# A change to a kernel

A Trainium2 kernel in Tile. Each change is traced through the code before it is run; then its result is given, and at the end why.

## The inputs

From the reference program:

~~~python
D_MODEL = 1024
BATCH = 1
SEQ = 256
DEPTH = 2
GRID_W = 64
CTX_LEN = 256
EPS = 1e-6
ROPE_BASE = 10000.0
Q_BLOCK = 128
MLA_HEADS = 8
MLA_Q_RANK = 256
MLA_KV_RANK = 256
MLA_NOPE = 64
MLA_ROPE = 32
MLA_V = 64
MLA_SCALE = (MLA_NOPE + MLA_ROPE) ** -0.5
DIFF_HEADS = 4
DIFF_DH = 64
SWA_HEADS = 8
SWA_KV_HEADS = 2
SWA_DH = 64
WINDOW = 128
SWA_BLOCK = WINDOW
D_FF = -(-8 * D_MODEL // (3 * 256)) * 256
N_BRANCH = 3
BRANCH_A = MLA_HEADS * MLA_V
BRANCH_B = DIFF_HEADS * 2 * DIFF_DH
BRANCH_C = SWA_HEADS * SWA_DH
KV_SPLITS = (MLA_KV_RANK, MLA_ROPE, 2 * DIFF_HEADS * DIFF_DH, DIFF_HEADS * 2 * DIFF_DH,
             SWA_KV_HEADS * SWA_DH, SWA_KV_HEADS * SWA_DH)
Q_SPLITS = (MLA_Q_RANK, 2 * DIFF_HEADS * DIFF_DH, SWA_HEADS * SWA_DH, N_BRANCH * D_MODEL)
KV_WIDTH = sum(KV_SPLITS)
IN_WIDTH = KV_WIDTH + sum(Q_SPLITS)
kernel_name = 'hybrid_mla_diff_swa_prefix_dit'
_drawn_inputs = setup_inputs
def setup_inputs(seed: int = 0) -> dict:
    key = jax.random.key(seed)
    ks = iter(jax.random.split(key, 32))
    L, D = DEPTH, D_MODEL
    def nrm(shape, std=1.0):
        return jax.random.normal(next(ks), shape, jnp.float32) * std
    def w(shape, fan_in, gain=1.0):
        return nrm(shape, gain * fan_in ** -0.5)
    def gain_vec(shape):
        return 1.0 + nrm(shape, 0.05)
    return {
        'x': nrm((BATCH, SEQ, D)),
        'c': nrm((BATCH, D)),
        'ctx': nrm((BATCH, CTX_LEN, D)),
        'c_ctx': nrm((D,)),
        'w_ada': w((L, D, 6 * D), D, 0.5),
        'b_ada': nrm((L, 6 * D), 0.05),
        'attn_pre_norm': gain_vec((L, D)),
        'attn_post_norm': gain_vec((L, D)),
        'ffn_pre_norm': gain_vec((L, D)),
        'ffn_post_norm': gain_vec((L, D)),
        'w_in': w((L, D, IN_WIDTH), D),
        'mla_q_norm': gain_vec((L, MLA_Q_RANK)),
        'w_uq': w((L, MLA_Q_RANK, MLA_HEADS * (MLA_NOPE + MLA_ROPE)), MLA_Q_RANK),
        'mla_kv_norm': gain_vec((L, MLA_KV_RANK)),
        'w_ukv': w((L, MLA_KV_RANK, MLA_HEADS * (MLA_NOPE + MLA_V)), MLA_KV_RANK),
        'diff_lambda': nrm((L, 4, DIFF_DH), 0.1),
        'diff_norm': gain_vec((L, 2 * DIFF_DH)),
        'swa_sink': nrm((L, SWA_HEADS), 0.5),
        'w_branch_a': w((L, BRANCH_A, D), BRANCH_A),
        'w_branch_b': w((L, BRANCH_B, D), BRANCH_B),
        'w_branch_c': w((L, BRANCH_C, D), BRANCH_C),
        'w_o': w((L, D, D), D),
        'w_gate_up': w((L, D, 2 * D_FF), D),
        'w_down': w((L, D_FF, D), D_FF),
    }
def setup_inputs(seed=0):
    import zlib
    import numpy as np
    out = dict(_drawn_inputs(seed))
    spreads = {}
    factors = {'ffn_post_norm': 2.788,
     'mla_q_norm': 8.0,
     'mla_kv_norm': 7.331,
     'diff_lambda': 6.965,
     'swa_sink': 200.0,
     'diff_norm': 8.0,
     'w_branch_c': 3.836}
    for name, (base, spread) in spreads.items():
        noise = np.random.default_rng([zlib.crc32(name.encode()), seed]).standard_normal(out[name].shape)
        drawn = base * np.exp(spread * noise) if base else spread * noise
        out[name] = jnp.asarray(drawn.astype(out[name].dtype))
    for name, factor in factors.items():
        out[name] = (out[name] * factor).astype(out[name].dtype)
    return out
~~~

## The kernel

This version passes the check below. Parts that the changes do not touch are left out, as marked.

~~~python
import math
from contextlib import ExitStack
import numpy as np
import concourse.bass as bass
import concourse.tile as tile
from concourse import mybir
from concourse._compat import with_exitstack
F32 = mybir.dt.float32
F32R = mybir.dt.float32r
BF16 = mybir.dt.bfloat16
AF = mybir.ActivationFunctionType
ALU = mybir.AluOpType
# ... lines 13 to 15 left out
P = 128
D = 1024
KD = D // P
# ... lines 19 to 27 left out
O_CKV, O_KR, O_DK, O_DV, O_SK, O_SV = 0, 256, 288, 800, 1312, 1440
# ... lines 29 to 67 left out
def trunk(ctx: ExitStack, tc: tile.TileContext, x, c, cx, c_ctx, w_ada, b_ada, attn_pre, attn_post,
          ffn_pre, ffn_post, w_in, q_norm, w_uq, kv_norm, w_ukv, diff_lambda, diff_norm, swa_sink,
          w_ba, w_bb, w_bc, w_o, w_gu, w_dn, const_a, const_b, out):
    nc = tc.nc
    cp = ctx.enter_context(tc.tile_pool(name="cp", bufs=1))
    wp = ctx.enter_context(tc.tile_pool(name="wp", bufs=2))
    bp = ctx.enter_context(tc.tile_pool(name="bp", bufs=1))
    sp = ctx.enter_context(tc.tile_pool(name="sp", bufs=2))
# ... lines 76 to 82 stand in the diff
        return bp.tile(shape, dt, tag="s8", bufs=11, name=name)
    def small(shape, name, bufs=3, dt=F32):
        return sp.tile(shape, dt, tag=name, bufs=bufs, name=name)
    def work():
        return sp.tile([P, 512], F32, tag="w2", bufs=7, name="work")
    ca = cp.tile([P, CA], F32, name="ca")
    nc.sync.dma_start(ca, const_a)
    ident, sel_f = ca[:, 0:128], ca[:, 128:130]
    vc = work()[:16, :P]
    nc.scalar.dma_start(vc[0:8], c.rearrange("o (t p) -> (o t) p", p=P))
    nc.scalar.dma_start(vc[8:16], c_ctx.rearrange("(t p) -> t p", p=P))
    vr = work()[:64, :P]
    nc.vector.memset(vr, 0.0)
    VAP, VFP, VQ, VKV, VDN = 0, 16, 32, 36, 40
    br = work()[:96, :P]
    nc.scalar.dma_start(br, b_ada.rearrange("l (t p) -> (l t) p", p=P))
# ... lines 99 to 107 left out
    def split_into(hi, lo, src, scale=None):
        if scale is None:
            nc.scalar.copy(hi, src)
# ... lines 111 to 116 left out
    def W(src, k, n, scale=None, keep=False, pieces=None, regroup=None):
        return {"src": pieces or [src], "k": k, "n": n, "scale": scale, "keep": keep, "regroup": regroup}
    def add(blocks, compute, tag=""):
        u = Unit(blocks, compute, tag)
        units.append(u)
        for b in blocks:
            b["unit"] = u
            flat.append(b)
    def do_load(b):
        r = wp.tile([P, 1024], F32, tag="raw", bufs=NRAW, name="raw")
# ... lines 127 to 132 left out
    def do_split(b):
# ... lines 134 to 136 left out
        else:
            hl = wp.tile([P, 2, 1024], F32R, tag="hl", bufs=NHL, name="hl")
        b["parts"] = [hl[:, i, :k * n].rearrange("p (k n) -> p k n", k=k) for i in range(2)]
        raw = b.pop("raw")
# ... lines 141 to 146 left out
        for o, c0, c1 in ((0, 0, m), (g * m, m, e)):
            hi, lo = (w[:, :, o:o + g * (c1 - c0)].rearrange("p k (g e) -> p k g e", g=g) for w in b["parts"])
            split_into(hi, lo, rv[:, :, :, c0:c1])
# ... lines 150 to 186 left out
    def flush():
        if fill["D"] is not None:
            for _ in fill["D"]:
                pass
        fill.update(D=None, acc=0.0)
    def start_fill(gen, rate):
        flush()
        fill.update(D=gen, n=rate, acc=0.0)
    def drive(n, side=None, ratio=1.0, at=()):
        acc, t, at = 0.0, 0.0, list(at)
        for _ in range(n):
            for cost in run_unit():
                fillers(cost)
                acc += cost * ratio
# ... lines 201 to 203 left out
                while side is not None and acc > 0:
# ... lines 205 to 207 left out
                    else:
                        acc -= v
        for _, f in at:
            f()
        if side is not None:
            for _ in side:
                pass
    def mm3(ps, a, b, asl, bsl, ks, first=True, last=True):
        for i, k in enumerate(ks):
            st, en = first and i == 0, last and i == len(ks) - 1
            nc.tensor.matmul(ps, lhsT=asl(a[0], k), rhs=bsl(b[0], k), start=st, stop=False)
            nc.tensor.matmul(ps, lhsT=asl(a[0], k), rhs=bsl(b[1], k), start=False, stop=False)
            nc.tensor.matmul(ps, lhsT=asl(a[1], k), rhs=bsl(b[0], k), start=False, stop=en)
            n = 1
            for s in ps.shape[1:]:
                n *= s
            yield 3 * n / 2400
    def now(gen):
        for _ in gen:
            pass
    def full(w, k):
        return w[:, k, :]
    def tok(t):
        return lambda w, k: w[:, k, t * P:(t + 1) * P]
    def cols(a, b):
        return lambda w, k: w[:, k, a:b]
    def rsqrt(ss, n, eps_n):
        r = small([P, n], f"rs{n}")
        nc.gpsimd.tensor_scalar(r, ss, eps_n, None, ALU.add)
        o = small([P, n], f"rq{n}")
        nc.gpsimd.tensor_tensor(o, r, mhalf[:, :n], ALU.pow)
        return o
    def sumsq(src, ss):
        j = work().bitcast(BF16)[:, :src.shape[-1]]
# ... lines 242 to 244 left out
    ps_ = bank("V")
# ... lines 246 to 249 left out
    def vectors():
        ps_ = bank("V")
# ... lines 252 to 257 left out
    def mod_finish(l, kind, q, m, pv):
        ns = pv.shape[-1]
        o = l * 48 + kind * 8 + 2 * q
        b = bt[:, o:o + 2].rearrange("p (f o) -> p f o", o=1).to_broadcast([P, 2, ns])
        mq = m[:, 2 * q:2 * q + 2, :ns]
        nc.vector.tensor_tensor(mq, pv, b, ALU.add)
        if kind in (1, 4):
            off = (VAP if kind == 1 else VFP) + 8 * l + 2 * q
            w = vt[:, off:off + 2].rearrange("p (f o) -> p f o", o=1).to_broadcast([P, 2, ns])
            nc.vector.scalar_tensor_tensor(mq, mq, 1.0, w, ALU.add, ALU.mult)
    def mod_tile(kind):
        return cp.tile([P, KD, 2], F32, tag=f"mod{kind}", name=f"mod{kind}")
    def ada_dve(l, kind, ns):
        gate = kind in (2, 5)
        m = bp.tile([P, 2, D], F32, tag="gw", bufs=1, name="gw") if gate else mod_tile(kind)
        mods[l, kind] = m
        src = w_ada[l]
        def raw(q, h):
            w = sp.tile([P, 4, 256], F32, tag="xt", bufs=2, name="aw")
            c0 = kind * D + q * 256
            nc.sync.dma_start(w, src[h * 512:(h + 1) * 512, c0:c0 + 256].rearrange("(k p) n -> p k n", p=P))
            return w
        nxt = raw(0, 0)
        for q in range(4):
            acc = sp.tile([P, 2, 256], F32, tag="acc", bufs=1, name="acc")
            if gate:
                bw = sp.tile([P, 2, 256], F32, tag="bw", bufs=1, name="bw")
                post = attn_post if kind == 2 else ffn_post
                c0 = kind * D + q * 256
                nc.sync.dma_start(bw[:, 0], b_ada[l:l + 1, c0:c0 + 256].to_broadcast([P, 256]))
                nc.sync.dma_start(bw[:, 1], post[l:l + 1, q * 256:(q + 1) * 256].to_broadcast([P, 256]))
            for h in range(2):
                w = nxt
                if (q, h) != (3, 1):
                    nxt = raw(q + h, 1 - h)
                for k in range(4):
                    for s in range(ns):
                        sc = siluc[:, s, 4 * h + k:4 * h + k + 1]
                        if h == 0 and k == 0:
                            nc.vector.tensor_scalar(acc[:, s], w[:, k], sc, None, ALU.mult)
                        else:
                            nc.vector.scalar_tensor_tensor(acc[:, s], w[:, k], sc, acc[:, s], ALU.mult, ALU.add)
                    yield 0.34 * ns
            yield 1.0
            yield 1.0
            ps = bank("T")
            if gate:
                for s in range(ns):
                    nc.tensor.matmul(ps[:, s * 256:(s + 1) * 256], lhsT=ones, rhs=acc[:, s], start=True, stop=True)
                pv = ps[:, :256 * ns].rearrange("p (s n) -> p s n", s=ns)
                mq = m[:, :ns, q * 256:(q + 1) * 256]
                nc.vector.tensor_tensor(mq, pv, bw[:, 0:1].to_broadcast([P, ns, 256]), ALU.add)
                for s in range(ns):
                    nc.vector.scalar_tensor_tensor(mq[:, s], mq[:, s], 32.0, bw[:, 1], ALU.mult, ALU.mult)
            else:
                n = 64 * ns
                for f in range(2):
                    for s in range(ns):
                        j = 32 * (f * ns + s)
                        nc.tensor.matmul(ps[j:j + 32, :P], lhsT=ones[:, :32], rhs=acc[:, s, f * P:(f + 1) * P], start=True, stop=True)
                sums = small([P, P], "sums", bufs=1)
                nc.scalar.copy(sums[:n], ps[:n, :P])
                yield 0.5
                ps = bank("T")
                nc.tensor.transpose(ps[:, :n], sums[:n], ident[:n, :n])
                mod_finish(l, kind, q, m, ps[:, :n].rearrange("p (f s z) -> p f s z", s=ns, z=32)[:, :, :, 0])
            yield 0.3
    def chain(*gens):
        for g in gens:
            yield from g
    cur = {}
    for t in range(4):
        src = cx if t < 2 else x
        cur[t] = src[0, (t % 2) * P:(t % 2 + 1) * P, :]
    def hT_tiles():
        return [bp.tile([P, KD, 512], F32R, tag="hT", bufs=2, name="hT") for _ in range(2)]
    def load_x(t):
        xt = sp.tile([P, D], F32, tag="xt", bufs=2, name="xt")
        nc.sync.dma_start(xt, cur[t])
        return xt
    def normed(xt):
        ss = small([P, 2], "ssn", bufs=4)
        for b in range(2):
            sumsq(xt[:, b * 512:(b + 1) * 512], ss[:, b:b + 1])
        sm = small([P, 1], "smn")
        nc.gpsimd.tensor_scalar(sm, ss[:, 0:1], ss[:, 1:2], D * EPS, ALU.add, ALU.add)
        r = small([P, 1], "rn")
        nc.gpsimd.tensor_tensor(r, sm, mhalf[:, :1], ALU.pow)
        xn = [work(), work()]
# ... lines 347 to 349 left out
    def transposed(xn, tag="T"):
        ps = bank(tag)
# ... lines 352 to 354 left out
    def modulate_T(xn, t, hT, col, ms, mb):
        s = 1 if t < 2 else 0
        for b in range(2):
            pv = transposed(xn[b], "TS"[b])
            f = work().rearrange("p (k n) -> p k n", k=4)
            ks = slice(4 * b, 4 * b + 4)
            for k in range(4):
                m, a = ms[:, 4 * b + k, s:s + 1], mb[:, 4 * b + k, s:s + 1]
                if b == 0:
                    nc.vector.tensor_scalar(f[:, k], pv[:, k], m, a, ALU.mult, ALU.add)
                else:
                    nc.scalar.activation(f[:, k], pv[:, k], AF.Identity, scale=m, bias=a)
            hi, lo = (w[:, ks, col:col + P] for w in hT)
            nc.scalar.copy(hi, f)
            (nc.gpsimd if b else nc.vector).tensor_tensor(lo, f, hi.bitcast(F32), ALU.subtract)
            yield 0.43
    def residual_early(y0):
        ss = small([P, 2], "ssy", bufs=5)
        sumsq(y0, ss[:, 0:1])
        return ss, y0
    def residual(t, early, y1, gw, xt):
        ss, y0 = early
        sumsq(y1, ss[:, 1:2])
        yg = [work(), work()]
        for h, y in enumerate((y0, y1)):
            nc.vector.tensor_tensor(yg[h], y, gw[:, 1 if t < 2 else 0, h * 512:(h + 1) * 512], ALU.mult)
        sm = small([P, 1], "smy")
        nc.gpsimd.tensor_scalar(sm, ss[:, 0:1], ss[:, 1:2], D * EPS, ALU.add, ALU.add)
        r = small([P, 1], "ry")
        nc.gpsimd.tensor_tensor(r, sm, mhalf[:, :1], ALU.pow)
        for h, g in enumerate(yg):
            hs = slice(h * 512, (h + 1) * 512)
            nc.vector.scalar_tensor_tensor(xt[:, hs], g, r, xt[:, hs], ALU.mult, ALU.add)
    xts = [sp.tile([P, D], F32, tag="xt", bufs=2, name="xt") for _ in range(2)] + [s8([P, D], F32, "xs") for _ in range(2)]
    zT = [s8([P, 4, 512], F32, "zT") for _ in range(2)]
    aws = {}
    def ada_load(kind, q):
        w = s8([P, 2, 4, 256], F32, "aw")
        for h in range(2):
            nc.sync.dma_start(w[:, h], w_ada[0, h * 512:(h + 1) * 512, kind * D + q * 256:kind * D + (q + 1) * 256]
                              .rearrange("(k p) n -> p k n", p=P))
        aws[kind, q] = w
# ... lines 397 to 404 left out
    hT = hT_tiles()
    mods[0, 1], mods[0, 0] = mod_tile(1), mod_tile(0)
    def first_norm():
        ss, xn, pt = {}, {}, {}
        def S(t):
# ... lines 410 to 420 left out
        def V(t):
            for b in range(2):
                dst = zT[b][:, :, t * P:(t + 1) * P]
# ... lines 424 to 430 left out
        ps = bank("S")
        for i, kind in enumerate((1, 0)):
# ... lines 433 to 440 left out
        ps = bank("S")
        for f in range(4):
            nc.tensor.matmul(ps[:, 2 * f:2 * f + 2], lhsT=asb[:, f * P:(f + 1) * P], rhs=sel_f, start=True, stop=True)
        for i, kind in ((1, 0), (0, 1)):
# ... lines 445 to 499 left out
    def constants():
        prepare(0)
        prepare(1)
        mk = work()[:, :256]
        nc.sync.dma_start(mk, const_b[:, 1024:1280])
        nc.sync.dma_start(sink, swa_sink.rearrange("l h -> (l h)").rearrange("(o n) -> o n", o=1).to_broadcast([P, DEPTH * 8]))
# ... lines 506 to 510 left out
    def rope(dst, ps, rows, cos, sin, mask):
        n = ps.shape[-1]
        sh = sp.tile([P, 256], F32, tag="rsh", bufs=2, name="rsh")[rows, :n]
        t1 = sp.tile([P, 256], F32, tag="rt1", bufs=2, name="rt1")[rows, :n]
# ... lines 515 to 517 left out
        nc.gpsimd.tensor_tensor(dst, t1, sh, ALU.add)
    def attend(steps):
        n = len(steps)
        d, e = steps[0].get("late", 4), steps[0].get("lag", 2)
        for j in range(n + d + 1):
            if j < n:
                steps[j]["S"]()
# ... lines 525 to 527 left out
            if 0 <= j - e < n and "T" in steps[j - e]:
                steps[j - e]["T"]()
                yield steps[j - e]["cost"][1]
            if 0 <= j - e - 1 < n and "V" in steps[j - e - 1]:
                steps[j - e - 1]["V"]()
# ... lines 533 to 536 left out
    def softmax_exp(st, ps, nk, sm, nm, floor=None):
# ... lines 538 to 540 left out
        st["p"] = work()
        nc.scalar.activation(st["p"][:, :nk], ps[:, :nk], AF.Exp, bias=nm, accum_out=sm)
    def p_T(st, nk, act):
        pt = bank("T")
        for k in range(nk // P):
            nc.tensor.transpose(pt[:, k * P:(k + 1) * P], st["p"][:, k * P:(k + 1) * P], ident)
        st["pT"] = work()
        if act:
            nc.scalar.copy(st["pT"][:, :nk], pt[:, :nk])
# ... lines 550 to 554 left out
            nc.tensor.matmul(av, lhsT=st["pT"][:, k * P:(k + 1) * P], rhs=v(k), start=k == 0, stop=k == n - 1)
    def out_T(o, f, oT, qts, scale=None):
        pt = bank("T")
        for i, t in enumerate(qts):
            nc.tensor.transpose(pt[:, i * P:(i + 1) * P], o[:, t], ident)
        n = P * len(qts)
        if f % 2 == 0:
            oT.append(s8([P, 2, 2, 512], F32R, "oT"))
        split_into(*[oT[f // 2][:, f % 2, j, 512 - n:512] for j in range(2)], pt[:, :n], scale)
# ... lines 564 to 570 stand in the diff
        qts = env["qts"]
        steps = []
        for f in range(4):
            hs = {}
            for t in qts:
                nk = 256 if t < 2 else 512
                pair = {}
                for m in range(2):
                    h = 2 * f + m
                    st = pair[m] = {"cost": (nk * passes / 2400, nk / P * 0.107, nk / P * 0.214), "late": 5, "lag": 3}
                    def S(st=st, h=h, t=t, nk=nk):
                        st["ps"] = bank("S")
# ... lines 583 to 585 left out
                            nc.tensor.matmul(st["ps"][:, :nk], lhsT=q, rhs=k, start=z == 0, stop=z == len(ops) - 1 and mk is None)
                        if mk is not None:
                            nc.tensor.matmul(st["ps"][:, mk[0] * P:(mk[0] + 1) * P], lhsT=identr, rhs=maskr[:, mk[1], :], start=False, stop=True)
                    def E(st=st, h=h, nk=nk, m=m, pair=pair):
                        if m == 0:
                            pair["sm"], pair["nm"] = small([P, 2], "sm2"), small([P, 2], "nm2")
# ... lines 592 to 596 left out
                        if sinks:
                            es = small([P, 2], "es")
                            nc.vector.tensor_tensor(es, nm, sk[0], ALU.add)
                            nc.scalar.activation(es, es, AF.Exp)
                            nc.vector.tensor_tensor(sm, sm, es, ALU.add)
                        rs = small([P, 2], "rsd")
# ... lines 603 to 609 left out
                    def T(st=st, nk=nk, m=m):
                        p_T(st, nk, m)
                    st.update(S=S, E=E, T=T)
                    if m:
                        def V(f=f, t=t, nk=nk, hs=hs, pair=pair):
                            if t == qts[0]:
                                hs["av"] = bank("V")
# ... lines 617 to 626 left out
                        st["V"] = V
# ... lines 628 to 632 left out
    def diff_steps(l, env):
        qts, nq = env["qts"], len(env["qts"])
        steps = []
        for h in range(4):
            hs = {}
            for i, t in enumerate(qts):
                nk = 256 if t < 2 else 512
                pair = {}
                for m in range(2):
                    st = {"cost": (nk * 2 / 2400, nk / P * 0.107, nk / P * 0.214), "late": 8, "lag": 3}
                    pair[m] = st
                    def S(st=st, h=h, t=t, nk=nk, m=m):
                        st["ps"] = bank("S")
                        ops = stacked(env["dQ", h], env["dA", h], env["dB"][:, h], m, t, nk)
                        for z, (q, k) in enumerate(ops):
                            nc.tensor.matmul(st["ps"][:, :nk], lhsT=q, rhs=k, start=z == 0, stop=z == 1)
                    def E(st=st, nk=nk, m=m, pair=pair):
                        if m == 0:
                            pair["sm"] = small([P, 2], "sm2")
                        softmax_exp(st, st["ps"], nk, pair["sm"][:, m:m + 1], small([P, 1], "nmd", bufs=4))
                        if m == 0:
                            return
                        rs = small([P, 2], "rsd")
# ... lines 656 to 660 left out
                    st.update(S=S, E=E)
                    if m == 1:
                        def T(st=st, nk=nk):
                            p_T(st, nk, 1)
                        def V(st=st, h=h, nk=nk, i=i, hs=hs):
                            if i == 0:
                                hs["av"] = bank("V")
                            weigh(st, nk, hs["av"][:, i * P:(i + 1) * P], lambda k: env["dv"][:, k, h * P:(h + 1) * P])
                            if i < nq - 1:
                                return
                            o = hs["o"] = work().rearrange("p (t e) -> p t e", e=P)
                            ob = o[:, qts[0]:4]
                            nc.scalar.copy(ob, hs["av"][:, :P * nq].rearrange("p (t e) -> p t e", e=P))
                            sq = work().rearrange("p (t e) -> p t e", e=P)
                            nc.gpsimd.tensor_tensor(sq[:, :nq], ob, ob, ALU.mult)
                            ssd = small([P, 4], "ssd")
                            nc.vector.tensor_reduce(ssd[:, :nq], sq[:, :nq], AX.X, ALU.add)
                            rq = rsqrt(ssd[:, :nq], nq, P * EPS)
                            nc.vector.tensor_tensor(ob, ob, rq.rearrange("p (t o) -> p t o", o=1).to_broadcast([P, nq, P]), ALU.mult)
                        st.update(T=T, V=V)
# ... lines 681 to 684 left out
    def mixers(l):
        env = L[l]
# ... lines 687 to 692 left out
        wl = w_in[l]
        def norm_T(ps, n, t, dst, wcol, extra=None):
            ss = small([P, 1], "ssn", bufs=4)
            sumsq(ps[:, :256], ss)
            rq = rsqrt(ss, 1, 256 * EPS)
            zn = work()
# ... lines 699 to 702 left out
            pt = bank("TS"[t % 2] if l else "S")
# ... lines 704 to 707 left out
            for i in range(2):
                src = pt[:, i * P:(i + 1) * P]
                o = [d[:, i, t * P:(t + 1) * P] for d in dst]
# ... lines 711 to 715 left out
        def kr_out(t, ps):
            dst = env["krT"][64:96, t * P:(t + 1) * P]
            if t < 2:
                nc.scalar.copy(dst, ps)
            else:
                cs = slice((t - 2) * P, (t - 1) * P)
                rope(dst, ps, slice(64, 96), c32[:, cs], s32[:, cs], SH8)
        def two_part(tag):
            t_ = s8([P, 2, 2, 512], F32R, tag)
            return [t_[:, 0], t_[:, 1]]
        CK = ((0, 3), (3, 6), (6, 8))
        def later(gens):
            for g in gens:
                next(g, None)
        if l == 0:
            def ckv(j):
# ... lines 732 to 738 stand in the diff
                        if j == 3:
                            env["nt", t] = norm_T(env["pc"][t], 288, t, env["ckvT"], 2, kr_out)
                            next(env["nt", t])
                return f
            def cq(j):
                def f(parts):
                    if j == 0:
                        env["cqT"] = two_part("cqT")
                        env["pq"] = [bank(tag) for tag in "TV"]
                    for t in range(4):
                        ps = env["pq"][t // 2][:, t % 2 * 256:t % 2 * 256 + 256]
                        yield from mm3(ps, [a[:, 2 * j:2 * j + 2] for a in env["hT"]], parts, tok(t), full, range(2),
                                       j == 0 and t % 2 == 0, j == 3 and t % 2 == 1)
                        if j == 3:
                            env["nq", t] = norm_T(ps, 256, t, env["cqT"], 0)
                            if t % 2:
                                next(env["nq", t - 1])
                                next(env["nq", t])
                return f
            for j in range(4):
                rows = wl[256 * j:256 * j + 256]
                add([W(rows[:, 0:288], 2, 288)], ckv(j), "ckv")
                add([W(rows[:, O_CQ:O_CQ + 256], 2, 256)], cq(j), "cq")
        else:
            def ck(t):
                def f(*parts):
                    if t == 2:
                        env["ck"] = parts
                        env["ckvT"], env["krT"] = two_part("ckvT"), s8([P, 512], F32, "krT")
                        env["cqT"] = two_part("cqT")
                    ps = bank()
                    for j, (k0, k1) in enumerate(CK):
                        yield from mm3(ps[:, :288], [a[:, k0:k1] for a in env["hT"]], env["ck"][j], tok(t), full, range(k1 - k0), j == 0, j == 2)
                    env["nt", t] = norm_T(ps, 288, t, env["ckvT"], 2, kr_out)
                    next(env["nt", t])
                    if t < 2:
                        return
                    ps = bank()
                    for j in range(2):
                        yield from mm3(ps[:, :256], [a[:, 4 * j:4 * j + 4] for a in env["hT"]], env["ck"][3 + j], tok(t), full, range(4), j == 0, j == 1)
                    env["nq", t] = norm_T(ps, 256, t, env["cqT"], 0)
                    next(env["nq", t])
                return f
            blocks = [W(wl[k0 * P:k1 * P, 0:288], k1 - k0, 288, keep=True) for k0, k1 in CK]
            blocks += [W(wl[512 * j:512 * j + 512, O_CQ:O_CQ + 256], 4, 256) for j in range(2)]
            for t in (2, 3, 0, 1):
                add(blocks if t == 2 else [], ck(t), "ck")
        def rotated(ps, n0):
            n = 512 - n0
            r = work()
            if n0 == 0:
                nc.scalar.copy(r[:, 0:256], ps[:, 0:256])
            rope(r[:, 256:512], ps[:, n - 256:n], slice(0, P), c64, s64, SH16)
            return r
        def proj_T(parts, n0):
            ps = bank()
            yield from mm3(ps[:, :512 - n0], parts, env["hT"], full, cols(n0, 512), range(KD))
            env["r"] = rotated(ps, n0)
        def stack_k(A, B, r):
            for m in range(2):
                rows, other = slice(64 * m, 64 * m + 64), slice(64 - 64 * m, 128 - 64 * m)
                nc.scalar.copy(A[rows, m], r[rows])
                nc.vector.tensor_tensor(B[rows], r[rows], A[rows, m].bitcast(F32), ALU.subtract)
                (nc.vector, nc.gpsimd)[m].tensor_copy(A[other, m], A[rows, m].bitcast(F32))
        def stack_q(Q, r, n0):
            cs = slice(n0, 512)
            for m in range(2):
                rows, other = slice(64 * m, 64 * m + 64), slice(64 - 64 * m, 128 - 64 * m)
                nc.scalar.copy(Q[rows, m, cs], r[rows, cs])
# ... lines 808 to 818 left out
            def f(parts):
                if h == 0:
                    env["dB"] = s8([P, 4, 512], F32R, "dB")
                qa = s8([P, 4, 512], F32R, "dQA")
                env["dQ", h], env["dA", h] = qa[:, 0:2], qa[:, 2:4]
                ps = bank()
                yield from with_due(mm3(ps, parts, env["hT"], full, full, range(KD)), h)
                stack_k(env["dA", h], env["dB"][:, h], rotated(ps, 0))
            return f
        def dq(h):
            def f(parts):
                yield from with_due(proj_T(parts, TQ0), 4 + h)
                stack_q(env["dQ", h], env["r"], TQ0)
            return f
        def add_dk(h):
            add([W(wl[:, O_DK + P * h:O_DK + P * h + P], KD, P)], dk(h), "dk")
        def add_dq(h):
            add([W(wl[:, O_DQ + P * h:O_DQ + P * h + P], KD, P, 0.125)], dq(h), "dq")
# ... lines 837 to 840 left out
        def ukv(g):
            def f(parts):
                if g == 0:
                    env["mv"] = s8([P, 4, 512], F32, "mv")
                kT = env["kT", g] = s8([P, 4, 512], F32, "kT")
                for h in range(0, 4, 2):
                    ps = bank()
                    yield from mm3(ps, parts, env["ckvT"], cols(h * 64, h * 64 + 128), full, range(2))
                    nc.scalar.copy(kT[0:64, h, :], ps[0:64])
                    nc.scalar.copy(kT[0:64, h + 1, :], ps[64:128])
                for t in range(4):
                    ps = bank()
                    yield from mm3(ps[:, :256], env["ckvT"], parts, tok(t), cols(256, 512), range(2))
                    nc.vector.tensor_copy(env["mv"][:, t, g * 256:(g + 1) * 256], ps[:, :256])
                for h in range(4):
                    nc.vector.tensor_copy(kT[64:96, h, :], env["krT"][64:96])
            return f
        def uq(g):
            def f(parts):
                qT = env["qT", g] = s8([P, 4, 512], F32, "qT")
                for h in range(0, 4, 2):
                    ps = bank()
                    yield from mm3(ps[:, :NQ], parts, env["cqT"], cols(h * 64, h * 64 + 128), cols(TQ0, 512), range(2))
                    nc.scalar.copy(qT[0:64, h, TQ0:512], ps[0:64, :NQ])
                    nc.scalar.copy(qT[0:64, h + 1, TQ0:512], ps[64:128, :NQ])
                ps = bank()
                yield from mm3(ps[:, :NQ], parts, env["cqT"], cols(256, 384), cols(TQ0, 512), range(2))
                r = work()
                rope(r[:, :256], ps[:, NQ - 256:NQ], slice(0, P), c32, s32, SH8)
                for h in range(4):
                    rows = slice(32 * h, 32 * h + 32)
                    if not last:
                        nc.scalar.copy(qT[64:96, h, 0:256], ps[rows, 0:256])
                    nc.vector.tensor_copy(qT[64:96, h, 256:512], r[rows, :256])
            return f
        for g in range(2):
            add([W(w_ukv[l][:, g * 512:(g + 1) * 512], 2, 512, regroup=(4, 64))], ukv(g), "ukv")
            add([W(w_uq[l][:, g * 384:(g + 1) * 384], 2, 384, regroup=(4, 64))], uq(g), "uq")
# ... lines 879 to 885 left out
        def sk(parts):
            t_ = s8([P, 3, 512], F32R, "sk")
            env["sA"], env["sB"] = t_[:, 0:2], t_[:, 2]
            yield from proj_T(parts, 0)
            stack_k(env["sA"], env["sB"], env["r"])
        def sv(parts):
            ps = bank()
            yield from mm3(ps, parts, env["hT"], full, full, range(KD))
            env["vT"] = work()
            nc.scalar.copy(env["vT"], ps)
        def sv_T():
            env["sv"] = sp.tile([P, 512], F32, tag="sv", bufs=1, name="sv")
            pt = bank()
            for t in range(4):
                nc.tensor.transpose(pt[:, t * P:(t + 1) * P], env["vT"][:, t * P:(t + 1) * P], ident)
            nc.scalar.copy(env["sv"], pt)
        def sq(i):
            def f(parts):
                if i % 2 == 0:
                    env["sQ", i // 2] = s8([P, 2, 2, 512], F32R, "sQ")
                yield from proj_T(parts, TQ0)
                stack_q(env["sQ", i // 2][:, i % 2], env["r"], TQ0)
                if i == 0:
                    sv_T()
            return f
        def add_swa():
            add([W(wl[:, O_SK:O_SK + P], KD, P)], sk, "s")
            add([W(wl[:, O_SV:O_SV + P], KD, P)], sv, "s")
# ... lines 914 to 934 stand in the diff
                yield from mm3(ps[:, :NQ], parts, env["hT"], full, cols(TQ0, 512), range(KD))
                env["gt", i % 2] = work()[:, :NQ]
                nc.scalar.activation(env["gt", i % 2], ps[:, :NQ], AF.Tanh, scale=0.5)
            return f
        def branch(bi, i0):
            def f(parts):
                if bi == 0 and i0 == 0:
                    env["acc"] = [s8([P, 4, 512], F32, "acc") for _ in range(2)]
                if bi == 2 and i0 % 4 == 0:
                    env["mh", i0 // 4] = s8([P, 4, 512], F32R, "mh")
                    env["ml", i0 // 4] = s8([P, 4, 512], F32R, "ml")
                for j in range(2):
                    i = i0 + j
                    ps = bank()
                    oT = env["oT", "abc"[bi]]
                    yield from mm3(ps[:, :NQ], parts, (0, 1), cols(P * j, P * j + P),
                                   lambda w, k: oT[k // 2][:, k % 2, w, TQ0:512], range(4))
                    g, a = env["gt", j], env["acc"][i // 4][:, i % 4, TQ0:512]
                    nc.vector.scalar_tensor_tensor(g if bi else a, g, 1.0, ps[:, :NQ], ALU.add, ALU.mult)
                    if bi == 1:
                        nc.gpsimd.tensor_tensor(a, a, g, ALU.add)
                    if bi == 2:
                        nc.vector.tensor_tensor(g, a, g, ALU.add)
                        split_into(env["mh", i // 4][:, i % 4, TQ0:512], env["ml", i // 4][:, i % 4, TQ0:512], g, 0.5)
            return f
        for bi, wb in enumerate((w_ba, w_bb, w_bc)):
            for i in range(0, 8, 2):
                for j in range(2):
                    o = O_G + D * bi + P * (i + j)
                    add([W(wl[:, o:o + P], KD, P)], gate(i + j), "gate")
                add([W(wb[l][:, P * i:P * i + 256], 4, 256)], branch(bi, i), "branch")
            if bi == 0:
                add_swa()
        def wo(t):
            def f(*parts):
                first = t == qts[0]
                if first:
                    env["wo"] = parts
                    env["xt"] = {q: load_x(q) for q in qts[:2]}
                y = [bank(), bank()]
                order = [(k, hf) for k in range(KD) for hf in range(2)] if first else [(k, hf) for hf in range(2) for k in range(KD)]
                for k, hf in order:
                    a = [env[m, k // 4][:, k % 4, t * P:(t + 1) * P] for m in ("mh", "ml")]
                    b = [w[:, 0, hf * 512:(hf + 1) * 512] for w in env["wo"][k]]
                    yield from mm3(y[hf], a, b, lambda w, k: w, lambda w, k: w, [0], k == 0, k == KD - 1)
                    if (k, hf) == (KD - 1, 0):
                        early = residual_early(y[0])
                env["ch", t] = post(t, early, y[1])
                next(env["ch", t])
            return f
        def post(t, early, y1):
            xt = env["xt"][t]
            residual(t, early, y1, mods[l, 2], xt)
            xd = dp.tile([P, D], F32, name=f"xd{l}_{t}")
# ... lines 989 to 997 left out
            yield from modulate_T(xn, t, env["hF"], i * P, mods[l, 4], mods[l, 3])
        env["wo_blocks"] = [W(w_o[l][k * P:(k + 1) * P, :], 1, D, keep=k < KD - 1) for k in range(KD)]
        for t in qts:
            add(env["wo_blocks"] if t == qts[0] else [], wo(t), "wo")
        def gu(i, g):
            def f(parts):
                ps = env["gu", g] = bank()
                yield from mm3(ps[:, :NQ], parts, env["hF"], full, cols(0, NQ), range(KD))
                if g:
                    gu_out(i, env["gu", 0], env["gu", 1])
            return f
        def gu_first(*parts):
            h = NQ // 2
            pss = [bank() for _ in range(4)]
            for hf in range(2):
                for j in range(4):
                    yield from mm3(pss[j][:, hf * h:hf * h + h], parts[j], env["hF"], full, cols(hf * h, hf * h + h), range(KD))
                    if hf and j % 2:
                        gu_out(j // 2, pss[j - 1], pss[j])
        def gu_out(i, pg, pu):
            if i % 2 == 0:
                env["aT"] = s8([P, 2, 2, 512], F32R, "aT")
            aT = env["aT"]
            sg = work()[:, :NQ]
            nc.scalar.activation(sg, pg[:, :NQ], AF.Silu)
# ... lines 1023 to 1025 left out
        def wgu(i, g, keep=False):
            return W(w_gu[l][:, DFF * g + P * i:DFF * g + P * (i + 1)], KD, P, keep=keep)
        lead = 0 if last else 2
        if lead:
            add([wgu(0, 0), wgu(0, 1), wgu(1, 0), wgu(1, 1, True)], gu_first, "gu")
        for i in range(lead, NF):
            for g in range(2):
                add([wgu(i, g)], gu(i, g), "gu")
        KO = 14
        order = qts if last else [2, 3, 0, 1]
# ... lines 1036 to 1042 stand in the diff
                        yield from mm3(env["y", t, hf], [a[:, i * P:(i + 1) * P] for a in env["a", k + j]],
                                       [w[:, j, :] for w in parts], lambda w, k_: w, lambda w, k_: w, [0], k + j == 0,
                                       hf == 0 and k + j == NF - 1)
                if hf == 0 and k == NF - 2:
                    for t in order:
                        env["early", t] = residual_early(env["y", t, 0])
            return f
        def down_last(t):
            def f(*parts):
                i = qts.index(t)
                if t == order[0]:
                    env["dl"] = parts
                    env["xt"] = {q: load_x(q) for q in order[:2]}
                for k in range(KO, NF):
                    yield from mm3(env["y", t, 1], [a[:, i * P:(i + 1) * P] for a in env["a", k]],
                                   [w[:, k % 2, :] for w in env["dl"][(k - KO) // 2]], lambda w, k_: w, lambda w, k_: w, [0],
                                   False, k == NF - 1)
                env["ch", t] = post2(t)
                next(env["ch", t])
            return f
        def post2(t):
            xt = env["xt"][t]
            residual(t, env["early", t], env["y", t, 1], mods[l, 5], xt)
            i = order.index(t)
# ... lines 1067 to 1070 left out
            if t >= 2:
                xd = dp.tile([P, D], F32, name=f"xe{l}_{t}")
# ... lines 1073 to 1075 left out
            if i + 2 < len(order):
                env["xt"][order[i + 2]] = load_x(order[i + 2])
            if i == 0:
                L[l + 1]["hT"] = hT_tiles()
            yield 0
            yield from modulate_T(xn, t, L[l + 1]["hT"], t * P, mods[l + 1, 1], mods[l + 1, 0])
        for hf in range(2):
            for k in range(0, NF if hf == 0 else KO, 2):
                add([W(w_dn[l][k * P:(k + 2) * P, hf * 512:(hf + 1) * 512], 2, 512)], down(hf, k), "dn")
        blocks = [W(w_dn[l][k * P:(k + 2) * P, 512:1024], 2, 512, keep=True) for k in range(KO, NF, 2)]
        for t in order:
            add(blocks if t == order[0] else [], down_last(t), "dl")
    def prepare(l):
        env = L[l]
        lam_init = 0.8 - 0.6 * math.exp(-0.3 * l)
        dl = work()[:, :256].rearrange("p (a b) -> p a b", a=4)
        nc.sync.dma_start(dl, diff_lambda[l:l + 1].to_broadcast([P, 4, 64]))
        dpr = work()[:, :128].rearrange("p (a b) -> p a b", a=2)
        nc.vector.tensor_tensor(dpr, dl[:, 0::2, :], dl[:, 1::2, :], ALU.mult)
        dsm = small([P, 2], "dsm", bufs=1)
        nc.vector.tensor_reduce(dsm, dpr, AX.X, ALU.add)
        dex = small([P, 2], "dex", bufs=1)
        nc.scalar.activation(dex, dsm, AF.Exp)
        lam = env["lam"] = small([P, 1], "lam", bufs=2)
        nc.vector.tensor_scalar(lam, dex[:, 0:1], dex[:, 1:2], lam_init, ALU.subtract, ALU.add)
    def norm_weights(l):
        env = L[l]
        lam_init = 0.8 - 0.6 * math.exp(-0.3 * l)
        dnw = env["dnw"] = small([P, 1], "dnw", bufs=2)
        nc.vector.tensor_scalar(dnw, vt[:, VDN + l:VDN + l + 1], (1.0 - lam_init) * math.sqrt(128.0), None, ALU.mult)
        qnw = env["qnw"] = small([P, 4], "qnw", bufs=2)
# ... lines 1107 to 1117 left out
    for l in range(DEPTH):
        env = L[l]
# ... lines 1120 to 1137 left out
        if l == 0:
            start_fill(chain(ada_dve(0, 4, 2), ada_dve(0, 3, 2), ada_dve(0, 2, 2)), FR[0])
        else:
            start_fill(ada_dve(1, 2, 1), FR[2])
        drive(count(("ukv", "uq", "dk", "dq", "dv")), attend(mla), R1[l])
        drive(count(("gate", "branch", "s")) - 24, attend(diff_steps(l, env)), R2[l])
# ... lines 1144 to 1149 left out
        flush()
        for i, t in enumerate(qts):
            ch = L[l]["ch", qts[i - 1]] if i else None
            drive(1, at=[(9.2, lambda: next(ch, None)), (10.1, lambda: next(ch, None))] if i else ())
        ch = L[l]["ch", qts[-1]]
        if not last:
            drive(1, at=[(9.0, lambda: next(ch, None)), (9.9, lambda: next(ch, None))])
            start_fill(chain(ada_dve(0, 5, 2), ada_dve(1, 1, 2), ada_dve(1, 0, 2), ada_dve(1, 4, 1), ada_dve(1, 3, 1)), FR[1])
        else:
            next(ch, None)
# ... lines 1160 to 1167 stand in the diff
            drive(2)
        else:
            drive(1)
            drive(1)
            drive(1, at=[(4.0, lambda: next(L[0]["ch", 2], None)), (5.0, lambda: next(L[0]["ch", 2], None))])
            drive(1, at=[(4.0, lambda: next(L[0]["ch", 3], None)), (5.0, lambda: next(L[0]["ch", 3], None))])
            L[l]["ch"] = {t: L[0]["ch", t] for t in range(4)}
_INS = ["x", "c", "ctx", "c_ctx", "w_ada", "b_ada", "attn_pre_norm", "attn_post_norm", "ffn_pre_norm",
        "ffn_post_norm", "w_in", "mla_q_norm", "w_uq", "mla_kv_norm", "w_ukv", "diff_lambda", "diff_norm",
        "swa_sink", "w_branch_a", "w_branch_b", "w_branch_c", "w_o", "w_gate_up", "w_down"]
def kernel(**inputs):
    import concourse.bacc as bacc
    from concourse.bass_utils import run_bass_kernel_spmd
    nc = bacc.Bacc("TRN2", target_bir_lowering=False, num_devices=1)
    arrays, args = {}, []
    for name, a in [(n, inputs[n]) for n in _INS] + list(zip(("const_a", "const_b"), _constants())):
        a = np.ascontiguousarray(a)
        arrays[f"in_{name}"] = a
        args.append(nc.dram_tensor(f"in_{name}", a.shape, mybir.dt.from_np(a.dtype), kind="ExternalInput").ap())
    args.append(nc.dram_tensor("out_x", (1, NTOK, D), F32, kind="ExternalOutput").ap())
# ... lines 1188 to 1191 left out
~~~

## The check

Each version is built for the chip and then run in the instruction-level simulator with its race detector on. The run must end, and the outputs must be finite and agree with the reference within bounds. A version can fail by a data race, a semaphore race, a deadlock, NaN or inf, wrong values, a read of memory that it has not written, or a refusal by the build. The simulator fills memory that was never written with NaN and refuses most reads of bytes that still belong to an earlier tile. Tile gives a tile its slot at its first write; tiles of one tag take their slots in the order in which the code first writes them, while other ready work may be reordered; a deadlock over slots is found when the kernel is built.

## Change 1, to the kernel above

~~~diff
--- before.py
+++ after.py
@@ -76,7 +76,7 @@
     pp = ctx.enter_context(tc.tile_pool(name="pp", bufs=1, space=PSUM))
     dp = ctx.enter_context(tc.tile_pool(name="dp", bufs=1, space=DRAM))
     ctx.enter_context(tc.manual_schedule(engines={mybir.EngineType.PE, mybir.EngineType.SP}))
-    BANKS = {"g": 4, "S": 2, "T": 1, "V": 1}
+    BANKS = {"g": 3, "S": 2, "T": 2, "V": 1}
     def bank(tag="g"):
         return pp.tile([P, 512], F32, tag=tag, bufs=BANKS[tag], name=f"ps{tag}")
     def s8(shape, dt, name):
@@ -564,7 +564,7 @@
     L = [{} for _ in range(DEPTH)]
     DUE = {0: {4: ("nt", 0), 6: ("nt", 1)}, 1: {0: ("nt", 2), 2: ("nt", 3), 4: ("nq", 0), 6: ("nq", 1)}, 4: {0: ("nq", 2), 2: ("nq", 3)}}
     ST = (2.0,3.5)
-    FR = (0.42, 0.53, 0.21, 0.2)
+    FR = (0.42, 0.7, 0.21, 0.2)
     R1, R2, R3 = (0.9, 0.6), (0.45, 0.45), (0.75, 0.9)
     L[0]["hT"] = hT
     def head64_steps(l, env, bn, passes, qk, v, sinks, mask):
@@ -732,7 +732,7 @@
                 def f(parts):
                     if j == 0:
                         env["ckvT"], env["krT"] = two_part("ckvT"), s8([P, 512], F32, "krT")
-                        env["pc"] = [bank() for _ in range(4)]
+                        env["pc"] = [bank(tag) for tag in "gggT"]
                     for t in range(4):
                         yield from mm3(env["pc"][t][:, :288], [a[:, 2 * j:2 * j + 2] for a in env["hT"]], parts, tok(t), full,
                                        range(2), j == 0, j == 3)
@@ -914,21 +914,23 @@
             for i in range(4):
                 o = [O_SQ + 256 * g + 64 * i for g in range(2)]
                 add([W(None, KD, P, 0.125, pieces=[wl[:, a:a + 64] for a in o])], sq(i), "s")
-        def dv(j):
-            def f(parts):
-                if j == 0:
+        def dv(c):
+            def f(*parts):
+                if c == 0:
                     env["dv"] = s8([P, 4, 512], F32, "dv")
-                    env["pv"] = [bank() for _ in range(4)]
                 for t in range(4):
-                    yield from mm3(env["pv"][t], [a[:, 2 * j:2 * j + 2] for a in env["hT"]], parts, tok(t), full, range(2), j == 0, j == 3)
-                    if j == 3:
-                        if t % 2:
-                            nc.scalar.copy(env["dv"][:, t], env["pv"][t])
-                        else:
-                            nc.vector.tensor_copy(env["dv"][:, t], env["pv"][t])
+                    ps = bank()[:, :256]
+                    for j in range(2):
+                        yield from mm3(ps, [a[:, 4 * j:4 * j + 4] for a in env["hT"]], parts[j], tok(t), full, range(4), j == 0, j == 1)
+                    dst = env["dv"][:, t, c * 256:(c + 1) * 256]
+                    if t % 2:
+                        nc.scalar.copy(dst, ps)
+                    else:
+                        nc.vector.tensor_copy(dst, ps)
             return f
-        for j in range(4):
-            add([W(wl[256 * j:256 * j + 256, O_DV:O_DV + 512], 2, 512)], dv(j), "dv")
+        for c in range(2):
+            o = O_DV + 256 * c
+            add([W(wl[512 * j:512 * j + 512, o:o + 256], 4, 256) for j in range(2)], dv(c), "dv")
         def gate(i):
             def f(parts):
                 ps = bank()
@@ -1036,7 +1038,7 @@
         def down(hf, k):
             def f(parts):
                 if k == 0:
-                    for t, tag in zip(order, "gggg" if hf == 0 else "TSSV"):
+                    for t, tag in zip(order, "gggT" if hf == 0 else "TSSV"):
                         env["y", t, hf] = bank(tag)
                 for i, t in enumerate(qts):
                     for j in range(2):
@@ -1160,8 +1162,8 @@
             next(ch, None)
             start_fill(ada_dve(1, 5, 1), FR[3])
         drive(count(("gu",)))
+        flush()
         drive(NF // 2)
-        flush()
         drive(count(("dn",)))
         L[l]["ch"] = {}
         if last:
~~~

### Trace

1. The diff, hunk by hunk.
   - `BANKS`: tag "g" goes from 4 slots to 3 and tag "T" from 1 to 2. S stays at 2 and V at 1.
   - `FR[1]`: 0.53 becomes 0.7, the rate of the filler started in layer 0 after `wo` and the first gate/up unit.
   - `ckv`: its four accumulators go from g,g,g,g to g,g,g,T.
   - `dv`: four k-quarter units over four held banks become two column-half units. Each unit takes one bank per token tile, with weight blocks W(…, 4, 256).
   - `down`: the hf 0 accumulators go from "gggg" to "gggT".
   - `flush()` moves ahead of `drive(NF // 2)`.

2. Space in PSUM. `pp.tile([P, 512], F32, …)` is 2048 bytes per partition, one bank. 3+2+2+1 = 8 banks, and the Trainium skill gives 8 banks of 2 KiB per partition. The pool fits, as 4+2+1+1 did.

3. `FR[1]`. It only changes how often the filler generator advances in `drive`. The generator is still run to its end by `flush`, so the mods it writes exist before `post2` reads `mods[l + 1, …]`. It writes no other new bytes.

4. `ckv` with "gggT". Unit j=0 makes pc[0..2] in g (three slots, all taken) and pc[3] in T slot 0. Then `cq` j=0 makes `[bank(tag) for tag in "TV"]`, taking T slot 1 and V. Are two T tiles open at once too many? The count is now 2, so both fit. At j=3, `norm_T` starts on each pc tile and its transpose uses "S" for layer 0. Four accumulators are in four banks, with start at j==0 only, so each group has its bank alone. The `cq` T bank holds two column halves with start only on t%2==0, as before.

5. `dv` operands. A block is 512 rows by 256 columns: k=4, n=256, 1024 elements, exactly the `raw` and `hl` width. `add([...2 blocks...], dv(c))` passes two parts, which `f(*parts)` collects.
   - For c=0, t=0: `ps = bank()[:, :256]`; j=0 covers hT k 0..3 with start, j=1 covers k 4..7 with stop. That is 8 k-tiles × 3 products, the same sum as before.
   - The destination `[:, t, 0:256]` is written; c=1 writes 256:512. All of `env["dv"]` is therefore filled: 4 tiles × 2 halves.
   - Each tile is copied by ScalarE or VectorE, both able to read PSUM, immediately after its group. One bank is held at a time, so three slots rotate freely.
   - The columns O_DV+256c match the old O_DV..O_DV+512 range.
   Nothing breaks here.

6. `down` with "gggT". Layer 0: order [2,3,0,1] gives y[2,0], y[3,0], y[0,0] in g and y[1,0] in T. `residual_early` reads them, but `residual` reads y0 again, so they stay live until `post2`. Then hf 1 takes "TSSV": y[2,1] in the second T slot, two S, one V. All eight banks are held. Could the filler ask for a T in this window? `ada_dve` calls `bank("T")`, but the moved `flush()` now ends the generator before `drive(NF // 2)`. `post2(2)` releases its T before `transposed` for tile 2 asks for one. The last layer zips only two tiles and holds fewer.

7. What other code holds several g tiles at once? Search for `bank()` without a tag.
   - `wo`: y has two per tile; three slots let the next y0 start, and its y1 waits for residual reads already issued by `next(env["ch", t])`.
   - `gu`: two, `env["gu", 0]` and `env["gu", 1]`.
   - `ck`, `ukv`, `uq`, `gate`, `branch`: one at a time.
   - `gu_first`: `pss = [bank() for _ in range(4)]`. This function is not in the diff, and it asks for four against three slots.

8. Run `gu_first` for layer 0, where `lead = 0 if last else 2` gives 2 and the unit is added. There NQ is 512, so h=256.
   - hf=0, j=0: matmuls into pss[0][:, 0:256]; first write, g slot A.
   - hf=0, j=1: pss[1], slot B. j=2: pss[2], slot C.
   - hf=0, j=3: the first write to pss[3]. It needs a fourth g slot, so one of pss[0..2] must be released, or an older g tile still on a slot. The older ones (`wo` banks) can free at most the three slots that exist.
   - pss[0] has later accesses: the hf=1, j=0 matmuls into `[:, 256:512]`, then `gu_out(0, pss[0], pss[1])`, issued when `hf and j % 2` is first true, at hf=1, j=1. pss[1] is read by that same call. pss[2] waits for `gu_out(1, …)` after hf=1, j=3.
   So every release lies behind TensorE matmuls issued after pss[3]'s first write.

9. Can the later matmuls move ahead? If TensorE work could be reordered, the hf=1 matmuls for j=0 and j=1 could run first, `gu_out` would read them, and slot A would come free. But `tc.manual_schedule(engines={mybir.EngineType.PE, mybir.EngineType.SP})` takes PE out of the scheduler's ordering, so its matmuls stay in written order; the line names exactly this engine. The hf=0, j=3 matmul blocks the PE stream, the hf=1 matmuls stand behind it, and the slot it needs is freed only by reads after those. The cycle is closed.

10. Does some line reduce the demand? pss tiles are all tag "g" by `bank()`'s default, and T's second slot is not open to that tag. The `gu_first` group needs all four weight blocks together and has no early drain between halves. With "g": 4 the four tiles fitted exactly, which is why it passed earlier. The hf/j order is the same on any schedule, so the fault does not depend on timing.

11. Weighing. `ckv`, `dv` and `down` were adapted to three g banks, and step 6's tight window is closed by the moved `flush()`. `gu_first` was left with four live g tiles. On the printed order PE waits for a slot that only its own later instructions can release, which the build finds while placing slots, before any value is computed. Forecast: a deadlock over the "g" slots at layer 0's first gate/up unit.

Verdict before the run: it deadlocks (chance of passing: 4 in 100).

### Result

The version deadlocked.

~~~text
DeadlockException: Deadlock detected!
Tile raw_6003 (needed by I-6004, InstDMACopy from kernel.py::131) is waiting for a slot of tag 'raw' (without tag= or offset=, a tile's tag is its name) of pool 'wp' (bufs=3); all of that tag's slots are held by raw_5349, raw_5759, raw_5761.
Tile hl_5994 (needed by I-5995, InstTensorCopy from kernel.py::110) is waiting for a slot of tag 'hl' (without tag= or offset=, a tile's tag is its name) of pool 'wp' (bufs=3); all of that tag's slots are held by hl_5337, hl_5342, hl_5753.
Tile psg_5766 (needed by I-5839, InstMatmult from kernel.py::218) is waiting for a slot of tag 'g' of pool 'pp' (bufs=3); all of that tag's slots are held by psg_5763, psg_5764, psg_5765.
If the tiles on a line above must be live at the same time, raise bufs= for their tag or give some of them another tag.
  line 1190, in kernel: with tile.TileContext(nc) as tc:
~~~

## Trying a fix

Steps 7 to 9 found this fault: `psg_5766`, fourth of `gu_first`'s `pss`, waits for tag 'g' at bufs=3, held by `psg_5763`, `psg_5764` and `psg_5765`. The `raw` and `hl` waits likely follow. The fourth tile needs another tag; V avoids the filler's and chain's T and S.

~~~diff
--- before.py
+++ after.py
@@ -1011,5 +1011,5 @@
         def gu_first(*parts):
             h = NQ // 2
-            pss = [bank() for _ in range(4)]
+            pss = [bank(tag) for tag in "gggV"]
             for hf in range(2):
                 for j in range(4):
~~~

Three g banks and V give `gu_first` four banks without raising the total of eight. The attention's V tiles are read before this unit, and the next printed V request, in `down` for hf 1, follows `gu_out`. The filler and `modulate_T` keep T and S. The remaining risk is a later deadlock that this one hid, in `down` or its handover to layer 1, or a V user in a left-out line; the printed order speaks against both. Chance of passing: 88 in 100.

The patched version passed the check.

The run confirms that four banks suffice once `gu_first` takes three from "g" and one from "V", and that no other fault that the check finds hid behind this one; the patched version was not run on a chip. The patch cures the fault and keeps every line of the change. That the attention's V tiles are read by then, and that no other V user interferes, rested partly on left-out lines. The run bears this out only for the version as a whole.

## Why change 1 failed

A tile keeps its slot until its last access. An engine whose instructions stay in written order therefore cannot first write a tile whose slot comes free only after its own later instructions, or after another engine's reads that wait for them. The rule comes from the code's slot counts, the PE entry in `manual_schedule` and the message. Before the change, `"g": 4` protected `pss = [bank() for _ in range(4)]`.

On a chip. The build stops while the instructions are being ordered, so no program exists and nothing reaches a chip.

The trace in hindsight. The forecast was right, and by the real cause. Steps 7 to 9 decided it: four live tiles in `gu_first`, three slots, and PE held in written order.

Step 6 counts the banks correctly: the string "TSSV" gives one T, two S and one V; with g,g,g,T that is eight. Its statement that "`post2(2)` releases its T before `transposed` for tile 2 asks for one" rests partly on left-out lines, as does step 4's account of `norm_T`. Step 11 is wrong to credit the move of `flush()` with closing step 6's window. The eight banks are held only from hf 1 on, and the old `flush()`, after the NF // 2 units of hf 0 that `drive(NF // 2)` runs, already ended the filler before hf 1. The forecast does not rest on this.

The failing build leaves `ckv`, `dv` and `down` unjudged. The patched version keeps those hunks and passes, though none of them was tested alone.

To carry over. When a change lowers the slot count of a shared tag, find every place that opens several tiles of it, including functions outside the diff, and count those live together on an engine held in written order.
